# A change to a kernel

A Trainium2 kernel in raw Bass. Each change is traced through the code before it is run; then its result is given, and at the end why.

## The inputs

From the reference program:

~~~python
D_MODEL = 1024
BATCH = 1
SEQ = 256
DEPTH = 1
CHUNK = 64
D_CONV = 512
CONV_WIDTH = 31
N_HEADS = 8
HEAD_DIM = 64
D_ATTN = N_HEADS * HEAD_DIM
D_MIX = D_CONV + D_ATTN
Q_BLOCK = 128
D_FF = 2816
EPS = 1e-6
N_IN = 2 * D_CONV + 3 * D_ATTN + N_HEADS
DEPTH_2 = 2
PLE_DIM = 256
N_A_LAYERS = DEPTH_2 // 2
N_B_LAYERS = DEPTH_2 - N_A_LAYERS
GDN_HEADS = 8
GDN_HEAD_DIM = 128
GDN_WIDTH = GDN_HEADS * GDN_HEAD_DIM
CONV_WIDTH_2 = 4
GDN_CHUNK = 64
SB_HEADS = 8
SB_HEAD_DIM = 128
SB_WIDTH = SB_HEADS * SB_HEAD_DIM
SB_BLOCK = 128
FFN_HIDDEN = -(-8 * D_MODEL // (3 * 256)) * 256
_drawn_inputs = setup_inputs
def setup_inputs(seed=0):
    out = dict(first_inputs(seed))
    for name, value in second_inputs(seed + 1).items():
        if name != "x":
            out[name + "_2"] = value
    return out
def setup_inputs(seed=0):
    import zlib
    import numpy as np
    out = dict(_drawn_inputs(seed))
    spreads = {}
    factors = {'conv_ln_b': 4.036,
     'ffn2_norm': 3.006,
     'ln_mix_2': 3.091,
     'ln_ffn_2': 3.456,
     'ln_ple_2': 8.0,
     'gdn_norm_2': 5.851,
     'kv_norm_2': 5.529,
     'k_norm_2': 8.0,
     'sb_q_norm_2': 8.0}
    for name, (base, spread) in spreads.items():
        noise = np.random.default_rng([zlib.crc32(name.encode()), seed]).standard_normal(out[name].shape)
        drawn = base * np.exp(spread * noise) if base else spread * noise
        out[name] = __import__('jax').numpy.asarray(drawn.astype(out[name].dtype))
    for name, factor in factors.items():
        out[name] = (out[name] * factor).astype(out[name].dtype)
    return out
~~~

## The kernel

This version passes the check below. Parts that the changes do not touch are left out, as marked.

~~~python
from contextlib import ExitStack
import math
import concourse.bass as bass
from concourse import mybir
F32 = mybir.dt.float32
F32R = mybir.dt.float32r
ALU = mybir.AluOpType
ACT = mybir.ActivationFunctionType
AX_X = mybir.AxisListType.X
P = 128
EPS = 1e-6
BIG = 1e30
def build_program(nc, a, out):
    SEQ, D = a["x"].shape[1:]
    NT = SEQ // P
    KD = D // P
    KF = a["ffn1_w2"].shape[1] // P
    NBLK = KF // 2
    DC = a["conv_b"].shape[1]
    CT = DC // P
    TAPS = a["conv_w"].shape[1]
# ... lines 22 to 24 left out
    H2 = a["gdn_a_log_2"].shape[1]
    HG = H2 // 4
# ... lines 27 to 30 left out
    RAW, SPLIT = 4, 4
    WARM = 11
    PE_TAPS = 6
    SLOT = 4 * 512
    slots, first = [], {}
    BESIDE = NBLK - 2
# ... lines 37 to 44 left out
    def stream_blocks(name, w, blocks):
        first[name] = len(slots)
        v = w.rearrange("(k p) n -> p k n", p=P)
        for c in blocks:
            for h in range(2):
                slots.append([(("rows", 4), v[:, 4 * h:4 * h + 4, c * 512:(c + 1) * 512])])
# ... lines 51 to 56 left out
    stream_wide("down0", a["ffn1_w2"][0])
    stream_blocks("mix", a["w_in"][0], (0, 1, 2, 3, 4))
    MIX_PAIRS = (2, 3, 0, 1)
# ... lines 60 to 66 stand in the diff
    stream_wide("ple_g0", a["ple_w_gate_2"][0])
    stream_blocks("kv", a["w_kv_2"], (0, 1))
    stream_blocks("sbq", a["sb_w_q_2"][0], (0, 1))
    stream_blocks("sbv", a["w_kv_2"], (2, 3))
# ... lines 71 to 87 left out
    with ExitStack() as ctx:
        def sb(name, shape, dt=F32):
            return ctx.enter_context(nc.sbuf_tensor(name, shape, dt))
        made = {}
        def sem(name):
            if name not in made:
# ... lines 94 to 100 stand in the diff
        }
        def did(name):
            return sem(next(engine for engine, names in ONCE.items() if name in names))
        def once(name):
            engine, names = next((engine, names) for engine, names in ONCE.items() if name in names)
            return sem(engine), names.index(name) + 1
        bank = [ctx.enter_context(nc.psum_tensor(f"bank{i}", [P, 512], F32)) for i in range(8)]
# ... lines 108 to 111 left out
        xs = sb("xs", [P, NT, D])
        with ExitStack() as lent:
            core_hi, core_lo = (lent.enter_context(nc.sbuf_tensor(n, [P, KD * SEQ], F32)) for n in ("core_hi", "core_lo"))
# ... lines 115 to 117 left out
        ident = sb("ident", [P, P])
        ones = sb("ones", [P, P])
        upto = sb("upto", [P, P])
# ... lines 121 to 133 left out
        narrow_g = sb("narrow_g", [P, KD, 2, 2 * H2], F32R)
        fold_m = sb("fold_m", [2 * H1, H1])
        fold_g = sb("fold_g", [4 * H2, 2 * H2])
        a_log = sb("a_log", [P, H2])
# ... lines 138 to 154 left out
        (u, gs, y, a_nat, ln_row, qz, kz, v1, mask1, mask_r, ident_r, diag, zf, zfe, lf, cumx, p2, pT1, nmx, rsum, rinv, yA,
         yst, yms, yrs, y_nat, flT, c_sums, c_nmean, c_ssq, c_var, c_rstd) = region([
# ... lines 157 to 163 left out
            ("rsum", [P, NT, H1], F32), ("rinv", [P, NT, H1], F32), ("yA", [P, NT, DC], F32),
            ("yst", [P, NT], F32), ("yms", [P, NT], F32), ("yrs", [P, NT], F32),
            ("y_nat", [P, NT, DC], F32), ("flT", [2 * H1, SEQ], F32), ("c_sums", [P, NT], F32), ("c_nmean", [P, NT], F32),
# ... lines 167 to 179 stand in the diff
        abT = dg[0:4 * H2, 0:2, :].rearrange("p a b -> p (a b)")
        vT = v_or_TU[:].rearrange("p (h t) -> p h t", h=H2)
        (vs, kn, xThi2, xTlo2, skT, sqT, sab, sq_s, smask, sbig, neg_tri, neg_one, kss, kms, krs) = region([
            ("vs", [P, NT, D], F32), ("kn", [P, NT, D], F32), ("xThi2", [P, KD, SEQ], F32R), ("xTlo2", [P, KD, SEQ], F32R),
            ("skT", [P, H2, SEQ], F32), ("sqT", [P, H2, SEQ], F32), ("sab", [P, H2, 384], F32), ("sq_s", [P, D], F32),
            ("smask", [P, 384], F32), ("sbig", [P, P], F32),
            ("neg_tri", [P, P], F32), ("neg_one", [P, P], F32), ("kss", [P, 2, NT, H2], F32), ("kms", [P, 2, NT, H2], F32),
            ("krs", [P, 2, NT, H2], F32)])
# ... lines 188 to 203 stand in the diff
        w_hi, w_lo, w_used = sem("w_hi"), sem("w_lo"), sem("w_used")
        def out_bank(t, h):
# ... lines 206 to 293 left out
        def _(act):
            split_to = [FIRST]
            steps = [0]
            def step(ins):
                steps[0] += 1
                ins.then_inc(sem("act_step"), 1)
                act.wait_ge(sem("act_step"), steps[0])
            def split(n):
                while split_to[0] < min(n, NSLOT):
                    w = split_to[0]
                    act.wait_ge(raw_in[w % RAW], arrived[w])
                    if w >= SPLIT:
                        act.wait_ge(w_used, w - SPLIT + 1)
                    act.activation(whi[w % SPLIT][:], raw[w % RAW][:], ACT.Copy).then_inc(w_hi, 1)
                    split_to[0] += 1
# ... lines 309 to 385 left out
            def mixer1():
# ... lines 387 to 394 left out
                def diagonals(taps):
                    for k in taps:
                        for c in range(CT):
                            ins = act.activation(diag[:, CT * k + c, :], ident[:], ACT.Copy,
                                                 scale=tap[:, c, TAPS - PE_TAPS + k:TAPS - PE_TAPS + k + 1])
# ... lines 400 to 436 left out
                for i in range(2):
                    for r in range(2):
                        row = slice((1 - r) * D1, (1 - r) * D1 + 1)
# ... lines 440 to 476 left out
                for t in range(NT):
                    act.wait_ge(sem("a_T"), t + 1)
                    act.activation(xThi[:, CT:KD, t * P:(t + 1) * P], bank[4 + t][:].rearrange("p (k c) -> p k c", k=4),
                                   ACT.Copy).then_inc(sem("a_hi"), 1)
                for t in range(NT):
                    act.wait_ge(sem("c_aff"), t + 1)
                    act.activation(aff[:, t, :], aff[:, t, :], ACT.Silu).then_inc(sem("c_silu"), 1)
                    act.wait_ge(sem("c_silu"), t + 1)
                    act.wait_ge(sem("c_ss"), t + 1)
                    act.activation(xs[:, t, 0:DC], aff[:, t, :], ACT.Square, accum_out=c_ssq[:, 1, t:t + 1]).then_inc(sem("c_rms"), 1)
                for t in range(NT):
                    act.wait_ge(sem("c_outT"), t + 1)
                    act.activation(xThi[:, 0:CT, t * P:(t + 1) * P], bank[t][:].rearrange("p (k c) -> p k c", k=4),
                                   ACT.Copy).then_inc(sem("c_hi"), 1)
                split(last_group("mix_out") + SPLIT)
# ... lines 492 to 513 stand in the diff
                        act.wait_ge(sem("g_ss"), 4)
                        step(act.activation(lkq[:].rearrange("p t h -> p (t h)"), bank[6][:, 0:4 * H2], ACT.Ln, bias=eps_col[:, 0:1]))
                        act.activation(lkq[:], lkq[:], ACT.Copy, scale=-0.5).then_inc(did("g_lkq"), 1)
                        act.wait_ge(*once("g_vec"))
                        act.activation(vec[:, CKS:CQS + 1, :, :], vec[:, ROWA:ROWQ + 1, :, :], ACT.Exp)
                        act.activation(vec[:, CVN:BETA + 1, :, :], vec[:, CVN:BETA + 1, :, :], ACT.Exp).then_inc(did("g_vexp"), 1)
                        for g in range(HG):
                            act.wait_ge(sem("g_kn"), g + 1)
                            act.activation(knat[:, 4 * g:4 * g + 4, :].rearrange("p h c -> p (h c)"), bank[4 + g][:], ACT.Copy)\
                                .then_inc(sem("g_knat"), 1)
                    act.wait_ge(w_used, s + 2 * b + 2)
                    if b:
                        act.wait_ge(sem("g_conv"), 4 * W4 * b)
                    for i in range(2):
# ... lines 528 to 538 stand in the diff
                    if b < 4:
                        step(ins)
                        if b:
                            act.wait_ge(sem("g_ss"), b)
# ... lines 543 to 556 stand in the diff
                def head_squares(t, g, head):
                    for h in range(4 * g, 4 * g + 4):
                        ins = act.activation(bv[:, 0, h * P:(h + 1) * P], head(h), ACT.Square, accum_out=oss[:, t, h:h + 1])
                    if g == HG - 1:
                        ins.then_inc(sem("g_oss"), 1)
                for g in range(HG):
                    act.wait_ge(sem("r_vn"), g + 1)
                    act.activation(VN[g][:].rearrange("p h c -> p (h c)"), bank[g][:], ACT.Copy).then_inc(sem("r_vn_in"), 1)
# ... lines 565 to 573 left out
                    act.activation(VN[g][:].rearrange("p h c -> p (h c)"), bank[6 + g][:], ACT.Copy).then_inc(sem("r_vn_in"), 1)
# ... lines 575 to 699 left out
            norm(4, 2, "gdn", before=lambda t: norm_sum(FINAL, t, sem("x_ready"), 2 * 2 + t + 1))
# ... lines 701 to 715 left out
        def _(pool):
            steps = [0]
            def step(ins):
                steps[0] += 1
                ins.then_inc(sem("pool_step"), 1)
                pool.wait_ge(sem("pool_step"), steps[0])
# ... lines 722 to 763 left out
            def mixer2():
# ... lines 765 to 773 left out
                pool.wait_ge(w_used, first["gdn"])
                pool.memset(u4[:, :, 0:PAD4], 0.0).then_inc(did("g_zero"), 1)
# ... lines 776 to 787 left out
                step(ins)
                for i, v in enumerate(views):
                    b = 2 ** (i + 1)
# ... lines 791 to 809 stand in the diff
                norm(7)
                pool.wait_ge(w_used, first["kv"])
# ... lines 812 to 834 left out
        def _(dve):
            split_to = [FIRST]
            steps = [0]
            def step(ins):
                steps[0] += 1
                ins.then_inc(sem("dve_step"), 1)
                dve.wait_ge(sem("dve_step"), steps[0])
            def split(n):
                while split_to[0] < min(n, NSLOT):
                    w = split_to[0]
                    dve.wait_ge(w_hi, split_done(w))
                    dve.tensor_tensor(wlo[w % SPLIT][:], raw[w % RAW][:], whi[w % SPLIT][:].bitcast(F32),
                                      ALU.subtract).then_inc(w_lo, 1)
                    split_to[0] += 1
# ... lines 849 to 928 left out
            def mixer1():
                s = first["mix"]
                taps = [0]
                def convolve(n):
                    for k in range(taps[0], min(taps[0] + n, TAPS - PE_TAPS)):
                        for c in range(CT):
                            src = u[:, c, k:k + SEQ]
# ... lines 936 to 1009 left out
                for t in range(NT):
                    dve.wait_ge(sem("c_hi"), t + 1)
                    dve.tensor_tensor(xTlo[:, 0:CT, t * P:(t + 1) * P], bank[t][:].rearrange("p (k c) -> p k c", k=4),
                                      xThi[:, 0:CT, t * P:(t + 1) * P].bitcast(F32), ALU.subtract).then_inc(sem("c_lo"), 1)
            def by_head(v, t, g):
                return vec[:, v, t, 4 * g:4 * g + 4].unsqueeze(2).broadcast_to([P, 4, P])
            def mixer2():
                s = first["gdn"]
                def log_decay():
                    dve.wait_ge(*once("g_ab"))
                    z7 = bank[7][:, SEQ:SEQ + 4 * H2].rearrange("p (t h) -> p t h", t=NT)
                    dve.tensor_tensor(zab[:, :, 0:H2], z7[:, :, 0:H2], dt_bias[:].unsqueeze(1).broadcast_to([P, NT, H2]), ALU.add)
                    step(dve.tensor_copy(zab[:, :, H2:], z7[:, :, H2:]))
                    dve.scalar_tensor_tensor(out=eab[:], in0=zab[:], scalar=-1.0, in1=zab[:], op0=ALU.mult, op1=ALU.min)\
                       .then_inc(did("g_z"), 1)
                    dve.wait_ge(*once("g_ln"))
                    dve.scalar_tensor_tensor(out=gl[:, :, H2:], in0=zab[:, :, H2:], scalar=0.0, in1=eab[:, :, H2:],
                                             op0=ALU.min, op1=ALU.subtract)
                    step(dve.scalar_tensor_tensor(out=gl[:, :, 0:H2], in0=zab[:, :, 0:H2], scalar=0.0, in1=eab[:, :, 0:H2],
                                                  op0=ALU.max, op1=ALU.add))
# ... lines 1030 to 1047 stand in the diff
                    if b == 5:
                        dve.wait_ge(*once("g_lkq"))
                        dve.wait_ge(*once("g_cum_in"))
# ... lines 1051 to 1057 left out
                        dve.tensor_tensor(vec[:, ROWA], vec[:, TMP], lk, ALU.add).then_inc(did("g_vec"), 1)
                    dve.wait_ge(sem("g_u"), b + 1)
                    if b:
                        dve.wait_ge(*y4_free(b))
                    for k in range(W4):
                        for c in range(4):
                            w, src = tap4[:, 4 * b + c, k:k + 1], u4[:, c, k:k + SEQ]
                            if k == 0:
                                ins = dve.tensor_scalar(y4[:, c, :], src, w, None, ALU.mult)
                            else:
                                dve.wait_ge(sem("g_conv"), 4 * (W4 * b + k - 1) + c + 1)
# ... lines 1069 to 1113 stand in the diff
                        dve.wait_ge(sem("i_Y"), n + q + 1)
                        dve.tensor_tensor(Y[q].rearrange("p (h i j) -> p h i j", h=4, j=b),
# ... lines 1116 to 1126 stand in the diff
                            if l < 5:
                                ins = dve.transpose(U[q - 1].rearrange("p h c -> p (h c)"), T[q - 1].rearrange("p h c -> p (h c)"))
                            else:
# ... lines 1130 to 1145 stand in the diff
                    dve.tensor_tensor(R2[g][:], bv[:, 1, g * 512:(g + 1) * 512].rearrange("p (h c) -> p h c", h=4), TQ[g][:],
                                      ALU.subtract).then_inc(sem("r_r"), 1)
                def gated(t, head):
# ... lines 1149 to 1290 left out
        def _(pe):
            xT, hT, pT, xT2 = (xThi, xTlo), (hThi, hTlo), (pThi, pTlo), (xThi2, xTlo2)
# ... lines 1293 to 1317 left out
            def wide(name, src, ready=None, middle=None, pairs=None, order=None, k_ready=None, ready_t=None):
# ... lines 1319 to 1321 left out
                for i, t in order:
# ... lines 1323 to 1333 left out
                    ins = rows(s + i, t, src, k0, 2, [out_bank(t, 0), out_bank(t, 1)], i == 0, i == n - 1)
                    if t == NT - 1:
# ... lines 1336 to 1342 stand in the diff
                seen = set()
                for h, t in order:
                    if h == 0 and k_ready:
                        k_ready(t)
                    if h not in seen:
                        pe.wait_ge(w_lo, split_done(s + h))
# ... lines 1349 to 1362 stand in the diff
                        if h == 0 and k_ready:
# ... lines 1364 to 1369 stand in the diff
                                off = (c % 2) * SEQ
                                ins = passes(banks[c // 2][:, off + tok.start:off + tok.stop],
                                             [x[:, at:at + P] for x in ring(s + h)],
                                             [x[:, 4 * h + k, tok] for x in src],
                                             t == 0 and h == 0 and k == 0 and c % 2 == 0, h == 1 and k == 3)
                        if t == len(tiles) - 1:
                            ins.then_inc(w_used, 1)
            def narrow_cols(psum, weights, n):
                for k in range(KD):
                    both = weights[:, k].rearrange("p i n -> p (i n)")
                    pe.matmul(psum[0:2 * n, 0:SEQ], both, xThi[:, k, :], start=k == 0, stop=False, skip_group_check=True)
                    ins = pe.matmul(psum[0:n, 0:SEQ], weights[:, k, 0, :], xTlo[:, k, :], start=False, stop=k == KD - 1,
                                    skip_group_check=True)
                return ins
# ... lines 1384 to 1387 left out
            def tile_ready(name):
                def ready(t):
                    if t:
                        turn_T(name, t)
                    turned(name, t)
                return ready
            def ffn(f):
# ... lines 1395 to 1427 left out
                for j in range(2 if f else 0, NBLK):
# ... lines 1429 to 1433 left out
                    block_rows(up_slot(f, j), xT, [bank[2 * (j % 2) + t] for t in range(NT)],
                               k_ready=tile_ready("n0") if j == 0 else None, tilewise=j == 0, done0="ffn_mm0",
                               free=(lambda t: pe.wait_ge(sem("ffn_h"), 2 * (NBLK * f + j - 2) + t + 1)) if j >= 2 else None)
# ... lines 1437 to 1461 left out
            def mixer1():
# ... lines 1463 to 1485 left out
                for j in range(H1 // 2):
                    for t in range(NT):
                        off = (j % 2) * SEQ + t * P
# ... lines 1489 to 1492 left out
                def scores(h):
# ... lines 1494 to 1496 left out
                    for t in range(NT):
                        c = slice(0, P) if t == 0 else slice(P, 384)
                        d = slice(0, P) if t == 0 else slice(2 * P, 384)
                        pe.matmul(S_[:, c], qz[:, h, t * P:(t + 1) * P], kz[:, h, 0:P * (t + 1)], start=t == 0, stop=False,
                                  skip_group_check=True)
# ... lines 1502 to 1539 left out
                for t in range(NT):
                    for c in range(CT):
                        ins = pe.matmul(bank[t][:, c * P:(c + 1) * P], y[:, c, t * P:(t + 1) * P], ident[:], start=False, stop=True,
                                        skip_group_check=True)
# ... lines 1544 to 1564 left out
            def mixer2():
                s = first["gdn"]
                def squares(b):
                    pe.wait_ge(sem("g_sq"), b + 1)
                    for c in range(4):
                        for t in range(NT):
                            col = t * 2 * H2 + 4 * b + c
                            ins = pe.matmul(bank[6][:, col:col + 1], sq4[:, c, t * P:(t + 1) * P], ones[:, 0:1], start=True, stop=True)
                    ins.then_inc(sem("g_ss"), 1)
# ... lines 1574 to 1593 stand in the diff
                        for g in range(HG):
# ... lines 1595 to 1626 stand in the diff
                    for q in range(UNITS):
                        pe.wait_ge(*((sem("i_T0"), q + 1) if l == 1 else (sem("i_T"), n + q + 1 - UNITS)))
                        for h in range(4):
# ... lines 1630 to 1644 stand in the diff
                    for h in range(4):
                        ins = pe.matmul(psum[:, h * P:(h + 1) * P], lhs(h), rhs(h), start=True, stop=True)
# ... lines 1647 to 1655 stand in the diff
                for g in range(HG):
                    pe.wait_ge(sem("r_vne"), g + 1)
                    heads(bank[4 + g], lambda h: knat[:, 4 * g + h, :], lambda h: VNE[g][:, h, :]).then_inc(sem("r_S"), 1)
                for g in range(1, HG):
                    first_out(g)
                pe.wait_ge(sem("i_T"), UNITS * 6)
                for g in range(HG):
                    pe.wait_ge(sem("r_S_in"), g + 1)
                    heads(bank[6 + g], lambda h: qkT[:, H2 + 4 * g + h, last], lambda h: S[:, 4 * g + h, :]).then_inc(sem("r_kS"), 1)
                for g in range(HG):
                    heads(bank[g], lambda h: qkT[:, 4 * g + h, last], lambda h: S[:, 4 * g + h, :]).then_inc(sem("r_qS"), 1)
                for g in range(HG):
                    pe.wait_ge(sem("r_r"), g + 1)
                    heads(bank[6 + g], lambda h: U[HG + g][:, h, :], lambda h: R2[g][:, h, :]).then_inc(sem("r_vn"), 1)
                turn_T("gdn", 0)
                for g in range(HG):
                    pe.wait_ge(sem("r_vn_in"), HG + g + 1)
# ... lines 1673 to 1846 left out
~~~

## The check

Each version is built for the chip and then run in the instruction-level simulator with its race detector on. The run must end, and the outputs must be finite and agree with the reference within bounds. A version can fail by a data race, a semaphore race, a deadlock, NaN or inf, wrong values, a read of memory that it has not written, or a refusal by the build. The simulator fills memory that was never written with NaN and refuses most reads of bytes that still belong to an earlier tile. The race detector takes semaphore waits and drains, with what follows from them, as order. Queue order serves between TensorE's matmuls and transposes, except in the row-tile case below; on another engine it does not order a compute instruction's write after an earlier compute instruction's read, whatever the distance. It also counts as data races, when nothing orders them, two engines on one PSUM bank and 32-partition quadrant, reads included; two matmuls from different row tiles of one tiling mode into one bank and quadrant; and two Pool instructions in which different Q7 cores both read or both write the same 16 partitions, the cores being counted from each operand's start partition. A wait on an engine's compute instruction covers its earlier compute instructions. Most reads of SBUF or PSUM bytes last written under another tensor's name are refused, padding included.

## Change 1, to the kernel above

~~~diff
--- before.py
+++ after.py
@@ -60,7 +60,7 @@
     stream_wide("mix_out", a["w_out"][0], MIX_PAIRS)
     stream_gate_up("up1", a["ffn2_w13"][0])
     stream_wide("down1", a["ffn2_w2"][0])
-    stream_blocks("gdn", a["gdn_w_in_2"][0], (6, 7, 0, 1, 2, 3, 4, 5))
+    stream_blocks("gdn", a["gdn_w_in_2"][0], (6, 0, 1, 2, 3, 4, 5, 7))
     stream_wide("gdn_out", a["gdn_w_out_2"][0])
     stream_gate_up("up2", a["ffn_w_in_2"][0], 0)
     stream_wide("down2", a["ffn_w_out_2"][0])
@@ -94,7 +94,7 @@
                 made[name] = ctx.enter_context(nc.semaphore(name))
             return made[name]
         ONCE = {
-            "act_once": ("narrow_hi", "m_a", "m_flT", "m_diag0", "m_sig", "m_ln", "m_q", "m_cum_in", "m_diag1", "m_k", "m_cumT_in", "m_v", "g_abT", "g_ln", "g_cum_in", "g_lkq", "g_vexp"),
+            "act_once": ("narrow_hi", "m_a", "m_flT", "m_diag0", "m_sig", "m_ln", "m_q", "m_cum_in", "m_diag1", "m_k", "m_cumT_in", "m_v", "g_abT", "g_ln", "g_cum_in", "g_mask_r", "g_lkq", "g_vexp"),
             "pe_once": ("setup_T", "m_flx", "m_aT", "m_fl", "m_cum", "m_cumT", "g_abx", "g_ab", "g_cum"),
             "dve_once": ("m_tap", "narrow_lo", "m_u", "m_z", "m_lf", "g_z", "g_g", "g_vec", "s_qg"),
             "pool_once": ("consts", "folds", "m_zero_u", "m_minus", "g_zero", "g_masks", "s_masks"),
@@ -167,13 +167,13 @@
             ("c_ssq", [P, 2, NT], F32), ("c_var", [P, 2, NT], F32), ("c_rstd", [P, 2, NT], F32)])
         LNG, LNB, ONG = range(3)
         aff = xs[:, :, DC:]
-        (qkT, sg, zab, eab, gl, lkq, vec, knat, bv, dg, dec, AT, QKT, pair, lvl, maskT, S, oss, oms, ors, v_or_TU, u4, y4,
+        (qkT, sg, zab, eab, gl, lkq, vec, knat, bv, dg, dec, AT, QKT, pair, lvl, maskT, gident_r, gmask_r, S, oss, oms, ors, v_or_TU, u4, y4,
          sq4) = region(
             [("qkT", [P, 2 * H2, SEQ], F32), ("sg", [P, NT, D], F32), ("zab", [P, NT, 2 * H2], F32),
              ("eab", [P, NT, 2 * H2], F32), ("gl", [P, NT, 2 * H2], F32), ("lkq", [P, NT, 2 * H2], F32),
              ("vec", [P, 10, NT, H2], F32), ("knat", [P, H2, P], F32), ("bv", [P, NT, D], F32),
              ("dg", [P, 4, P], F32), ("dec", [P, 4, P], F32), ("AT", [P, HG, 4, P], F32),
-             ("QKT", [P, HG, 4, P], F32), ("pair", [P, P], F32), ("lvl", [P, 5, 64], F32), ("maskT", [P, P], F32), ("S", [P, H2, P], F32),
+             ("QKT", [P, HG, 4, P], F32), ("pair", [P, P], F32), ("lvl", [P, 5, 64], F32), ("maskT", [P, P], F32), ("gident_r", [P, P], F32R), ("gmask_r", [P, P], F32R), ("S", [P, H2, P], F32),
              ("oss", [P, NT, H2], F32), ("oms", [P, NT, H2], F32), ("ors", [P, NT, H2], F32),
              ("v_or_TU", [P, H2 * SEQ], F32), ("u4", [P, 4, PAD4 + SEQ], F32), ("y4", [P, 4, SEQ], F32),
              ("sq4", [P, 4, SEQ], F32)])
@@ -188,16 +188,17 @@
         def units(flat, n):
             return [flat[:, i * 512:(i + 1) * 512].rearrange("p (h c) -> p h c", h=4) for i in range(n)]
         flat = {name: x.rearrange("p a b -> p (a b)") for name, x in
-                (("u4", u4[:]), ("y4", y4[:]))}
-        tu0, tu1, a1, qk1 = units(v_or_TU, 2 * HG), units(core_hi, 2 * HG), units(core_lo, HG), units(flat["y4"], HG)
-        T, U = tu0[:HG] + tu1[:HG], tu0[HG:] + tu1[HG:]
-        A_, QK = [AT[:, g] for g in range(HG)] + a1, [QKT[:, g] for g in range(HG)] + qk1
+                (("xs", xs[:]), ("u4", u4[:]), ("y4", y4[:]))}
+        v0, c0, c1, x0, qk1 = (units(v_or_TU, HG), units(core_hi, 2 * HG), units(core_lo, HG), units(flat["xs"], 2 * HG),
+                               units(flat["y4"], HG))
+        A_, QK = [AT[:, g] for g in range(HG)] + x0[:HG], [QKT[:, g] for g in range(HG)] + qk1
+        U, T = x0[HG:] + c0[:HG], [dg[:]] + c0[HG:] + c1[:1]
         Y = [flat["u4"][:, i * 256:(i + 1) * 256] for i in range(2 * HG)]
         UNITS = NT * HG
         vn = sq4[:, 0:2, :].rearrange("p a t -> p (a t)").rearrange("p (h c) -> p h c", h=4)
         vne = sq4[:, 2:4, :].rearrange("p a t -> p (a t)").rearrange("p (h c) -> p h c", h=4)
-        DG, DEC = (dg, vn), (dec, vne)
-        VN, VNE, R2, TQ = (vn, T[0]), (vne, T[1]), (dg, dec), units(flat["u4"], HG)
+        DEC = (dec, vne)
+        VN, VNE, R2, TQ = (vn, v0[0]), (vne, v0[1]), (dg, dec), units(flat["u4"], HG)
         o2 = xs
         G_, GL, ROWA, ROWQ, COL, CKS, CQS, CVN, BETA, TMP = range(10)
         raw_in = [sem(f"raw_in{i}") for i in range(RAW)]
@@ -492,22 +493,28 @@
             def mixer2():
                 s = first["gdn"]
                 split(s + 1 + SPLIT)
-                for b in range(2):
-                    split(s + 2 * b + 1 + SPLIT)
-                    act.wait_ge(w_used, s + 2 * b + 2)
-                    for t in range(NT):
-                        ins = act.activation(sg[:, t, b * 512:(b + 1) * 512], bank[2 * b + t][:], ACT.Silu)
-                    ins.then_inc(sem("g_gate"), 1)
-                    if b == 0:
-                        act.wait_ge(*once("g_abx"))
-                        act.activation(abT, bank[7][0:4 * H2, 0:SEQ], ACT.Copy).then_inc(did("g_abT"), 1)
-                    split(s + 2 * b + 2 + SPLIT)
-                    if b == 0:
-                        act.wait_ge(*once("g_z"))
-                        act.activation(a_log[:], a_log[:], ACT.Exp)
-                        step(act.activation(eab[:], eab[:], ACT.Exp))
-                        act.activation(eab[:], eab[:], ACT.Ln, bias=1.0).then_inc(did("g_ln"), 1)
-                s += 4
+                act.wait_ge(w_used, s + 2)
+                for t in range(NT):
+                    ins = act.activation(sg[:, t, 0:512], bank[t][:], ACT.Silu)
+                ins.then_inc(sem("g_gate"), 1)
+                act.wait_ge(*once("g_abx"))
+                act.activation(abT, bank[7][0:4 * H2, 0:SEQ], ACT.Copy).then_inc(did("g_abT"), 1)
+                split(s + 2 + SPLIT)
+                act.wait_ge(*once("g_z"))
+                act.activation(a_log[:], a_log[:], ACT.Exp)
+                step(act.activation(eab[:], eab[:], ACT.Exp))
+                act.activation(eab[:], eab[:], ACT.Ln, bias=1.0).then_inc(did("g_ln"), 1)
+                def decay(n):
+                    q = n % UNITS
+                    t, g = q // HG, q % HG
+                    act.wait_ge(sem("g_row"), n + 1)
+                    if n >= 2:
+                        act.wait_ge(sem("g_AQ"), n - 1)
+                    for h in range(4):
+                        ins = act.activation(DEC[n % 2][:, h, :], bank[4 + n % 2][:, h * P:(h + 1) * P], ACT.Exp,
+                                             bias=vec[:, COL, t, 4 * g + h:4 * g + h + 1])
+                    ins.then_inc(sem("g_dec"), 1)
+                s += 2
                 for b in range(6):
                     split(s + 2 * b + 1 + SPLIT)
                     if b == 5:
@@ -528,11 +535,19 @@
                         ins = act.activation(u4[:, 2 * i:2 * i + 2, PAD4:], bank[2 * (b % 2) + i][:].rearrange("p (c t) -> p c t", c=2),
                                              ACT.Copy)
                     ins.then_inc(sem("g_u"), 1)
-                    if b == 0:
+                    if b == 1:
                         act.wait_ge(*once("g_cum"))
                         act.activation(vec[:, G_:GL + 1, :, :].rearrange("p v t h -> p (v t h)"), bank[7][:, 320:320 + 4 * H2], ACT.Copy)\
                         .then_inc(did("g_cum_in"), 1)
+                        act.wait_ge(*once("g_masks"))
+                        act.activation(gident_r[:], ident[:], ACT.Copy)
+                        act.activation(gmask_r[:], maskT[:], ACT.Copy).then_inc(did("g_mask_r"), 1)
+                    if b == 5:
+                        decay(0)
                     split(s + 2 * b + 2 + SPLIT)
+                    if b == 5:
+                        for n in range(1, UNITS):
+                            decay(n)
                     act.wait_ge(sem("g_conv"), 4 * W4 * (b + 1))
                     dst = qkT[:, 4 * b:4 * b + 4, :] if b < 4 else vT[:, 4 * (b - 4):4 * (b - 4) + 4, :]
                     ins = act.activation(dst, y4[:], ACT.Silu)
@@ -543,14 +558,23 @@
                         act.activation(sq4[:], dst, ACT.Square).then_inc(sem("g_sq"), 1)
                     else:
                         ins.then_inc(sem("g_v"), 1)
+                act.wait_ge(w_used, s + 14)
+                for t in range(NT):
+                    ins = act.activation(sg[:, t, 512:], bank[t][:], ACT.Copy)
+                ins.then_inc(sem("g_gate"), 1)
+                for n in range(UNITS, 2 * UNITS):
+                    decay(n)
+                split(s + 14 + SPLIT)
+                act.wait_ge(sem("g_gate"), 2)
+                act.activation(sg[:, :, 512:], sg[:, :, 512:], ACT.Silu).then_inc(sem("g_silu"), 1)
+                act.wait_ge(*once("g_vexp"))
                 for q in range(UNITS):
                     t, g = q // HG, q % HG
-                    for i in range(2):
-                        act.wait_ge(sem("g_decm"), 2 * q + i + 1)
-                        for h in range(4):
-                            ins = act.activation(DEC[i][:, h, :], DEC[i][:, h, :], ACT.Exp,
-                                                 bias=vec[:, COL, t, 4 * g + h:4 * g + h + 1])
-                        ins.then_inc(sem("g_dec"), 1)
+                    act.wait_ge(sem("g_vn"), q + 1)
+                    for h in range(4):
+                        ins = act.activation(bv[:, t, (4 * g + h) * P:(4 * g + h + 1) * P], bank[4 + q][:, h * P:(h + 1) * P], ACT.Copy,
+                                             scale=vec[:, BETA, t, 4 * g + h:4 * g + h + 1])
+                    ins.then_inc(sem("g_bv"), 1)
                 for q in range(UNITS):
                     act.wait_ge(sem("i_Y"), UNITS * 5 + q + 1)
                     act.activation(Y[q][64:], bank[q][64:, 0:256], ACT.Copy).then_inc(sem("i_Y6"), 1)
@@ -791,19 +815,6 @@
                     ins = select(v, ALU.is_ge, 0.0, 2 * b - 1, [[2 * b, 64 // b], [0, b]], -1)
                 ins.then_inc(did("g_masks"), 1)
                 pool.wait_ge(*once("g_zero"))
-                def diagonal(n):
-                    q, i = n // 2, n % 2
-                    t, g = q // HG, q % HG
-                    pool.tensor_tensor(DG[i][:], ident[:].unsqueeze(1).broadcast_to([P, 4, P]),
-                                       vec[:, ROWA + i, t, 4 * g:4 * g + 4].unsqueeze(2).broadcast_to([P, 4, P]),
-                                       ALU.mult).then_inc(sem("g_dg"), 1)
-                pool.wait_ge(*once("g_vec"))
-                pool.wait_ge(sem("g_ss"), 4)
-                diagonal(0)
-                diagonal(1)
-                for n in range(2, 2 * UNITS):
-                    pool.wait_ge(sem("g_row"), n - 1)
-                    diagonal(n)
                 for t in range(NT):
                     root(ors[:, t, :], oms[:, t, :], oss[:, t, :], P, ("g_oss", "g_ors"), t + 1)
             def mixer3():
@@ -1030,18 +1041,33 @@
                     dve.scalar_tensor_tensor(out=gl[:, :, 0:H2], in0=gl[:, :, 0:H2], scalar=-1.0,
                                              in1=a_log[:].unsqueeze(1).broadcast_to([P, NT, H2]), op0=ALU.mult, op1=ALU.mult)\
                        .then_inc(did("g_g"), 1)
-                split(s + 1 + SPLIT)
-                for b in range(2):
-                    split(s + 2 * b + 1 + SPLIT)
-                    dve.wait_ge(sem("g_gate"), b + 1)
+                def gate_gain(b):
                     for t in range(NT):
                         v = sg[:, t, b * 512:(b + 1) * 512].rearrange("p (h c) -> p h c", h=4)
                         dve.tensor_tensor(v, v, head_gain[:, GDNG:GDNG + 1, :].broadcast_to([P, 4, P]), ALU.mult)\
                            .then_inc(sem("g_sg"), 1)
-                    split(s + 2 * b + 2 + SPLIT)
-                    if b == 0:
-                        log_decay()
-                s += 4
+                def decayed(n):
+                    dve.wait_ge(sem("g_dec"), n + 1)
+                    dve.wait_ge(sem("g_kq"), n + 1)
+                    if n == UNITS + HG:
+                        dve.wait_ge(sem("g_v"), 2)
+                    dve.tensor_tensor((A_ + QK)[n], bank[6 + n % 2][:].rearrange("p (h c) -> p h c", h=4), DEC[n % 2][:], ALU.mult)\
+                       .then_inc(sem("g_AQ"), 1)
+                def paired(q):
+                    dve.wait_ge(sem("g_AQ"), q + 1)
+                    dve.tensor_tensor(U[q], A_[q], pair[:].unsqueeze(1).broadcast_to([P, 4, P]), ALU.mult).then_inc(sem("i_pair"), 1)
+                def unit_diagonal(q):
+                    dve.wait_ge(sem("i_pair"), q + 1)
+                    dve.tensor_tensor(U[q], U[q], ident[:].unsqueeze(1).broadcast_to([P, 4, P]), ALU.add).then_inc(sem("i_one"), 1)
+                def first_T(q):
+                    dve.wait_ge(sem("i_one"), q + 1)
+                    dve.transpose(T[q].rearrange("p h c -> p (h c)"), U[q].rearrange("p h c -> p (h c)")).then_inc(sem("i_T0"), 1)
+                split(s + 1 + SPLIT)
+                dve.wait_ge(sem("g_gate"), 1)
+                gate_gain(0)
+                split(s + 2 + SPLIT)
+                log_decay()
+                s += 2
                 dve.wait_ge(*once("g_zero"))
                 for b in range(6):
                     split(s + 2 * b + 1 + SPLIT)
@@ -1069,45 +1095,28 @@
                                 ins = dve.scalar_tensor_tensor(out=y4[:, c, :], in0=src, scalar=w, in1=y4[:, c, :],
                                                                op0=ALU.mult, op1=ALU.add)
                             ins.then_inc(sem("g_conv"), 1)
+                        if b == 5 and k in (1, 3):
+                            decayed(k // 2)
                     split(s + 2 * b + 2 + SPLIT)
                 dve.wait_ge(*once("g_masks"))
-                def masked(n):
-                    dve.wait_ge(sem("g_row"), n + 1)
-                    if n >= 2:
-                        dve.wait_ge(sem("g_AQ"), n - 1)
-                    dve.tensor_tensor(DEC[n % 2][:], bank[n % 4][:].rearrange("p (h c) -> p h c", h=4),
-                                      maskT[:].unsqueeze(1).broadcast_to([P, 4, P]), ALU.add).then_inc(sem("g_decm"), 1)
-                masked(0)
-                for n in range(2 * UNITS):
-                    if n + 1 < 2 * UNITS:
-                        masked(n + 1)
-                    dve.wait_ge(sem("g_dec"), n + 1)
-                    if n == 2 * HG:
-                        dve.wait_ge(sem("g_v"), 2)
-                    dve.wait_ge(sem("g_kq"), n + 1)
-                    dve.tensor_tensor((QK if n % 2 else A_)[n // 2], bank[4 + n % 4][:].rearrange("p (h c) -> p h c", h=4),
-                                      DEC[n % 2][:], ALU.mult).then_inc(sem("g_AQ"), 1)
-                dve.wait_ge(*once("g_vexp"))
-                for q in range(UNITS):
-                    t, g = q // HG, q % HG
-                    dve.wait_ge(sem("g_vn"), q + 1)
-                    dve.tensor_tensor(bv[:, t, g * 512:(g + 1) * 512].rearrange("p (h c) -> p h c", h=4),
-                                      bank[q][:].rearrange("p (h c) -> p h c", h=4), by_head(BETA, t, g), ALU.mult)\
-                       .then_inc(sem("g_bv"), 1)
-                for q in range(UNITS + 2):
-                    if q < UNITS:
-                        if q == 0:
-                            dve.wait_ge(sem("g_bv"), UNITS)
-                        dve.tensor_tensor(U[q], A_[q], pair[:].unsqueeze(1).broadcast_to([P, 4, P]), ALU.mult)\
-                           .then_inc(sem("i_pair"), 1)
-                    if 0 <= q - 1 < UNITS:
-                        dve.wait_ge(sem("i_pair"), q)
-                        dve.tensor_tensor(U[q - 1], U[q - 1], ident[:].unsqueeze(1).broadcast_to([P, 4, P]), ALU.add)\
-                           .then_inc(sem("i_one"), 1)
-                    if 0 <= q - 2:
-                        dve.wait_ge(sem("i_one"), q - 1)
-                        dve.transpose(T[q - 2].rearrange("p h c -> p (h c)"), U[q - 2].rearrange("p h c -> p (h c)"))\
-                           .then_inc(sem("i_T0"), 1)
+                decayed(2)
+                paired(0)
+                paired(1)
+                unit_diagonal(0)
+                first_T(0)
+                unit_diagonal(1)
+                decayed(3)
+                dve.wait_ge(w_used, s + 14)
+                first_T(1)
+                paired(2)
+                paired(3)
+                unit_diagonal(2)
+                first_T(2)
+                decayed(4)
+                unit_diagonal(3)
+                first_T(3)
+                decayed(5)
+                decayed(6)
                 for l in range(1, 6):
                     b, n = 2 ** l, UNITS * (l - 1)
                     for q in range(UNITS):
@@ -1116,11 +1125,13 @@
                                           bank[q][:].rearrange("p (h i j) -> p h i j", h=4, j=2 * b)[:, :, :, 0:b],
                                           lvl[:, l - 1, :].rearrange("p (i j) -> p i j", j=b).unsqueeze(1).broadcast_to([P, 4, 64 // b, b]),
                                           ALU.mult).then_inc(sem("i_Y_in"), 1)
+                    if l == 1:
+                        decayed(7)
                     for q in range(UNITS + 1):
                         if q < UNITS:
                             v = T[q].rearrange("p h (i j) -> p (h i) j", j=2 * b)[:, :, 0:b]
                             dve.wait_ge(sem("i_Z"), n + q + 1)
-                            dve.tensor_tensor(v, v, bank[4 + q][:, 0:256].rearrange("p (n j) -> p n j", j=b), ALU.subtract)\
+                            dve.tensor_tensor(v, v, bank[q][:, 0:256].rearrange("p (n j) -> p n j", j=b), ALU.subtract)\
                                .then_inc(sem("i_T"), 1)
                         if q:
                             dve.wait_ge(sem("i_T"), n + q)
@@ -1130,16 +1141,20 @@
                                 for r in (0, 64):
                                     ins = dve.transpose(U[q - 1][r:r + 32, :, r + 32:r + 64], T[q - 1][r + 32:r + 64, :, r:r + 32])
                             ins.then_inc(sem("i_U"), 1)
+                split(s + 14 + SPLIT)
                 for q in range(UNITS):
                     dve.wait_ge(sem("i_Z"), UNITS * 5 + q + 1)
-                    dve.tensor_tensor(U[q][0:64, :, 64:], U[q][0:64, :, 64:], bank[4 + q][0:64, 0:256].rearrange("p (h c) -> p h c", h=4),
+                    dve.tensor_tensor(U[q][0:64, :, 64:], U[q][0:64, :, 64:], bank[q][0:64, 0:256].rearrange("p (h c) -> p h c", h=4),
                                       ALU.subtract)\
                        .then_inc(sem("i_T"), 1)
-                dve.wait_ge(sem("g_sg"), 4)
                 for g in range(HG):
                     dve.wait_ge(sem("r_vn_in"), g + 1)
                     dve.tensor_tensor(VNE[g][:], VN[g][:], by_head(CVN, 0, g), ALU.mult)\
                        .then_inc(sem("r_vne"), 1)
+                dve.wait_ge(sem("g_silu"), 1)
+                gate_gain(1)
+                dve.wait_ge(sem("g_sg"), 4)
+                dve.wait_ge(sem("g_bv"), UNITS)
                 for g in range(HG):
                     dve.wait_ge(sem("r_kS"), g + 1)
                     step(dve.tensor_tensor(TQ[g][:], bank[6 + g][:].rearrange("p (h c) -> p h c", h=4), by_head(CKS, 1, g), ALU.mult))
@@ -1336,7 +1351,7 @@
                         ins.then_inc(w_used, 1)
                     elif i == n - 1:
                         ins.then_inc(sem("wide_mm0"), 1)
-            def block_rows(s, src, banks, k_ready=None, tilewise=False, done0=None, free=None, halfway=None):
+            def block_rows(s, src, banks, k_ready=None, tilewise=False, done0=None, free=None, beside=None):
                 order = [(h, t) for h in range(2) for t in range(NT)]
                 if tilewise:
                     order.sort(key=lambda x: x[1])
@@ -1349,14 +1364,14 @@
                         seen.add(h)
                     if h == 0 and free:
                         free(t)
-                    if halfway and (h, t) == (1, 0):
-                        halfway()
+                    if beside:
+                        beside(h, t)
                     ins = rows(s + h, t, src, 4 * h, 4, [banks[t]], h == 0, h == 1)
                     if h == 1 and t == 0 and done0:
                         ins.then_inc(sem(done0), 1)
                     if t == NT - 1:
                         ins.then_inc(w_used, 1)
-            def block_cols(s, src, banks, k_ready=None):
+            def block_cols(s, src, banks, k_ready=None, halfway=None):
                 tiles = [slice(0, SEQ)] if k_ready is None else [slice(t * P, (t + 1) * P) for t in range(NT)]
                 for t, tok in enumerate(tiles):
                     for h in range(2):
@@ -1364,6 +1379,8 @@
                             k_ready(t)
                         if t == 0:
                             pe.wait_ge(w_lo, split_done(s + h))
+                        if h and halfway:
+                            halfway()
                         for k in range(4):
                             for c in range(4):
                                 at = k * 512 + c * P
@@ -1574,20 +1591,21 @@
                 def gate_logits():
                     pe.wait_ge(*once("g_abT"))
                     folded(bank[7], SEQ, abT, fold_g, 2 * H2).then_inc(did("g_ab"), 1)
-                for b in range(2):
-                    block_rows(s + 2 * b, xT, [bank[2 * b], bank[2 * b + 1]], k_ready=tile_ready("n4") if b == 0 else None,
-                               tilewise=b == 0, halfway=gate_logits if b else None)
+                block_rows(s, xT, [bank[0], bank[1]], k_ready=tile_ready("n4"), tilewise=True)
+                narrow_cols(bank[7], narrow_g, 2 * H2).then_inc(did("g_abx"), 1)
+                s += 2
+                for b in range(6):
                     if b == 0:
-                        narrow_cols(bank[7], narrow_g, 2 * H2).then_inc(did("g_abx"), 1)
-                pe.wait_ge(*once("g_g"))
-                for t in range(NT):
-                    pe.matmul(bank[7][:, 320 + t * H2:320 + (t + 1) * H2], upto[:], gl[:, t, 0:H2], start=True, stop=True)
-                    ins = pe.matmul(bank[7][:, 336 + t * H2:336 + (t + 1) * H2], ones[:], gl[:, t, 0:H2], start=True, stop=True)
-                ins.then_inc(did("g_cum"), 1)
-                s += 4
-                for b in range(6):
-                    pe.wait_ge(*((sem("g_gate"), b + 1) if b < 2 else (sem("g_u"), b - 1)))
-                    block_cols(s + 2 * b, xT, [bank[2 * (b % 2)], bank[2 * (b % 2) + 1]])
+                        pe.wait_ge(sem("g_gate"), 1)
+                    if b >= 2:
+                        pe.wait_ge(sem("g_u"), b - 1)
+                    block_cols(s + 2 * b, xT, [bank[2 * (b % 2)], bank[2 * (b % 2) + 1]], halfway=None if b else gate_logits)
+                    if b == 1:
+                        pe.wait_ge(*once("g_g"))
+                        for t in range(NT):
+                            pe.matmul(bank[7][:, 320 + t * H2:320 + (t + 1) * H2], upto[:], gl[:, t, 0:H2], start=True, stop=True)
+                            ins = pe.matmul(bank[7][:, 336 + t * H2:336 + (t + 1) * H2], ones[:], gl[:, t, 0:H2], start=True, stop=True)
+                        ins.then_inc(did("g_cum"), 1)
                     if 1 <= b <= 4:
                         squares(b - 1)
                     if b == 4:
@@ -1595,32 +1613,42 @@
                             for h in range(4):
                                 ins = pe.transpose(bank[4 + g][:, h * P:(h + 1) * P], qkT[:, H2 + 4 * g + h, 0:P], ident[:])
                             ins.then_inc(sem("g_kn"), 1)
-                pe.wait_ge(sem("g_knat"), HG)
-                pe.wait_ge(sem("g_u"), 6)
-                for n in range(2 * UNITS):
-                    q, i = n // 2, n % 2
+                def decay(n):
+                    q, i = n % UNITS, n // UNITS
                     t, g = q // HG, q % HG
                     tok = slice(t * P, (t + 1) * P)
-                    pe.wait_ge(sem("g_dg"), n + 1)
-                    if n >= 4:
-                        pe.wait_ge(sem("g_AQ"), n - 3)
-                    pe.matmul(bank[n % 4][:], ones[:], DG[i][:].rearrange("p h c -> p (h c)"), start=True, stop=True)\
-                      .then_inc(sem("g_row"), 1)
-                    off = H2 if i == 0 else 0
+                    row, kq = bank[4 + n % 2], bank[6 + n % 2]
+                    if n >= 2:
+                        pe.wait_ge(sem("g_dec"), n - 1)
+                    pe.matmul(row[:].rearrange("p (h c) -> p h c", h=4), gident_r[:], gmask_r[:].unsqueeze(1).broadcast_to([P, 4, P]),
+                              start=True, stop=False, skip_group_check=True)
                     for h in range(4):
-                        ins = pe.matmul(bank[4 + n % 4][:, h * P:(h + 1) * P], qkT[:, H2 + 4 * g + h, tok],
-                                        qkT[:, off + 4 * g + h, tok], start=True, stop=True)
+                        ins = pe.matmul(row[:, h * P:(h + 1) * P], vec[:, ROWA + i, t, 4 * g + h:4 * g + h + 1].broadcast_to([P, P]),
+                                        ident[:], start=False, stop=True, skip_group_check=True)
+                    ins.then_inc(sem("g_row"), 1)
+                    if n >= 2:
+                        pe.wait_ge(sem("g_AQ"), n - 1)
+                    off = 0 if i else H2
+                    for h in range(4):
+                        ins = pe.matmul(kq[:, h * P:(h + 1) * P], qkT[:, H2 + 4 * g + h, tok], qkT[:, off + 4 * g + h, tok],
+                                        start=True, stop=True)
                     ins.then_inc(sem("g_kq"), 1)
+                def values(q):
+                    t, g = q // HG, q % HG
+                    pe.wait_ge(sem("g_AQ"), 2 * UNITS)
+                    for h in range(4):
+                        ins = pe.transpose(bank[4 + q][:, h * P:(h + 1) * P], vT[:, 4 * g + h, t * P:(t + 1) * P], ident[:])
+                    ins.then_inc(sem("g_vn"), 1)
+                pe.wait_ge(sem("g_knat"), HG)
+                pe.wait_ge(*once("g_vec"))
+                pe.wait_ge(*once("g_mask_r"))
+                pe.wait_ge(sem("g_u"), 5)
+                block_rows(s + 12, xT, [bank[0], bank[1]], beside=lambda h, t: decay(NT * h + t))
+                for n in range(UNITS, 2 * UNITS):
+                    decay(n)
+                pe.wait_ge(sem("g_u"), 6)
+                pe.wait_ge(sem("g_gate"), 2)
                 pe.wait_ge(sem("g_v"), 2)
-                for q in range(UNITS):
-                    t, g = q // HG, q % HG
-                    pe.wait_ge(sem("g_decm"), UNITS + q + 1)
-                    for h in range(4):
-                        ins = pe.transpose(bank[q][:, h * P:(h + 1) * P], vT[:, 4 * g + h, t * P:(t + 1) * P], ident[:])
-                    ins.then_inc(sem("g_vn"), 1)
-                pe.wait_ge(sem("g_AQ"), 2 * UNITS)
-                for i in range(6):
-                    pe.matmul(bank[7][:], ident[:], sg[:, 0, 0:512], start=True, stop=True)
                 for l in range(1, 7):
                     b, n = 2 ** l, UNITS * (l - 1)
                     k = slice(0, P if l < 6 else 64)
@@ -1630,15 +1658,18 @@
                             c = slice(0, P if l < 6 else 64)
                             ins = pe.matmul(bank[q][:, h * c.stop:(h + 1) * c.stop], A_[q][k, h, :], T[q][k, h, c], start=True, stop=True)
                         ins.then_inc(sem("i_Y"), 1)
+                    if l in (2, 3):
+                        for q in range(HG):
+                            values(HG * (l - 2) + q)
                     for q in range(UNITS):
                         pe.wait_ge(*((sem("i_one"), q + 1) if l == 1 else (sem("i_U"), n + q + 1 - UNITS)))
                         pe.wait_ge(*((sem("i_Y_in"), n + q + 1) if l < 6 else (sem("i_Y6"), q + 1)))
                         for h in range(4):
                             c = slice(h * 64, (h + 1) * 64)
                             if l < 6:
-                                ins = pe.matmul(bank[4 + q][:, c], U[q][:, h, :], Y[q][:, c], start=True, stop=True)
+                                ins = pe.matmul(bank[q][:, c], U[q][:, h, :], Y[q][:, c], start=True, stop=True)
                             else:
-                                ins = pe.matmul(bank[4 + q][0:64, c], Y[q][64:, c], U[q][64:, h, 64:], start=True, stop=True)
+                                ins = pe.matmul(bank[q][0:64, c], Y[q][64:, c], U[q][64:, h, 64:], start=True, stop=True)
                         ins.then_inc(sem("i_Z"), 1)
                 last = slice(P, 2 * P)
                 def heads(psum, lhs, rhs):
@@ -1647,9 +1678,11 @@
                     return ins
                 for g in range(HG):
                     pe.wait_ge(sem("i_T"), UNITS * 5 + g + 1)
+                    pe.wait_ge(sem("g_bv"), g + 1)
                     heads(bank[g], lambda h: U[g][:, h, :], lambda h: bv[:, 0, (4 * g + h) * P:(4 * g + h + 1) * P])\
                         .then_inc(sem("r_vn"), 1)
                 def first_out(g):
+                    pe.wait_ge(sem("i_T"), UNITS * 5 + 2 + g + 1)
                     pe.wait_ge(sem("r_vn_in"), g + 1)
                     heads(bank[2 + g], lambda h: QK[g][:, h, :], lambda h: VN[g][:, h, :]).then_inc(sem("r_o"), 1)
                 first_out(0)
~~~

### Trace

1. Hunks in order, with NT=2, HG=2, UNITS=4, P=128.
 - The `gdn` stream becomes blocks 6, 0–5, 7.
 - `g_mask_r` enters `act_once`.
 - The region gains `gident_r` and `gmask_r`, 512 B each.
 - `T`, `U`, `A_`, `DEC`, `VN`, `VNE` move among xs, core_hi, core_lo, dg and v_or_TU.
 - ACT: one early gate block, `decay(n)`, mask copies, late gate, and bv scaling from bank[4+q].
 - Pool loses `diagonal`.
 - DVE: `decayed`, `paired`, `unit_diagonal` and `first_T` are interleaved; Z is read from bank[q].
 - PE: `beside` and `halfway` hooks, a mask+row accumulation, `values` in banks 4–7, Z into bank[q], and new waits on `g_bv` and `i_T`.

2. Counter order. `once` takes a position in the tuple, so the ACT increments must occur as listed. ACT issues g_abT, g_ln, then at b=1 g_cum_in and g_mask_r, then at b=5 g_lkq and g_vexp, which matches. PE issues g_abx, then g_ab from `halfway`, then g_cum at b=1. `if h and halfway` fires once, since `tiles` has one entry without `k_ready`.

3. Slots. Let F = first["gdn"] and s = F+2 after `s += 2`. Gate block 7 sits in s+12 and s+13, the fifteenth and sixteenth slots, so `w_used, s + 14` means every projection is done. At b=5 ACT splits below s+15. Slot s+14 needs w_used ≥ s+11, met by b=5's first half, which waits on `g_u` 4. DVE splits to the same point and frees PE for `s + 12`. `split(s + 14 + SPLIT)` comes after w_used s+14 on ACT, so slot s+17 can proceed. The streams do not stall.

4. Early gate deadlock? PE in b=0's second half waits g_abT. ACT gives it after w_used F+2 and g_abx, both earlier on PE. DVE `log_decay` waits g_ab from that hook, g_z leads to g_ln, then g_g, and PE waits g_g only after block 1's matmuls. Block 1's slots F+4 and F+5 were split by `split(s + 2 + SPLIT)` with the old s, before `log_decay`. No cycle.

5. Decay, first trips. PE waits g_knat 2, g_vec, g_mask_r, g_u 5; `decay(0)` writes banks 4 and 6 and `decay(1)` banks 5 and 7. Bank 4/5 readers end at g_knat. Bank 6's reader (the Ln) and bank 7's reader (the cum copy) precede g_lkq and g_cum_in, on which DVE waited before g_vec. Banks 0 and 1 are free at g_u 5, because b=4 used them and b=5 uses 2 and 3.
 ACT `decay(0)` follows g_u 6 and needs g_row 1. DVE after conv k=1 needs g_dec 1 and g_kq 1, giving g_AQ 1. ACT `decay(1)` follows `split(s+16)`, whose slot s+15 needs w_used s+12, already waited. DVE at k=3 gets g_dec 2.

6. Middle trips. PE n=2 waits g_dec 1 before bank 4 and g_AQ 1 before bank 6; ACT n=2 waits g_AQ 1 before rewriting `dec`. At n=3 all three use 2. ACT then waits g_conv 96, which DVE completes without needing n=2. DVE's `decayed(2)` and `decayed(3)` need g_dec 3 and 4, given before that wait.
 For n=4, ACT first needs w_used s+14; PE reaches it after n=3's waits (g_dec 2, g_AQ 2). PE n=4 needs g_dec 3 and g_AQ 3.
 For n=7: PE needs g_dec 6 and g_AQ 6, and DVE runs `decayed(5)` and `(6)` before level 1. `decayed(7)` comes after level 1's Y reads, and PE's level-1 Y needs only i_T0, g_u, g_gate and g_v. No cycle.

7. Is the row arithmetic the same? The f32r matmul gives identity times mask, the mask itself, with start set over the whole bank. Each following fp32 matmul has lhsT `vec[..].broadcast_to([P, P])` and rhs `ident`, so out[m,n] = vec[n], the value that `ones` by `DG` gave. It adds because the bits were set by the first. Visible entries have mask 0; the others should go to zero under Exp. Both f32r operands are written as F32R by ACT, 512 columns fill one bank, and step 0 in the free dimension is an ordinary pattern. Copy with a pointer scale already appears in `diagonals`.

8. Storage. `U[0:2]` are xs columns 1024–2047, `A_[2:4]` xs 0–1023. The PE's reads of the normalised input for n4 precede the decay matmuls, and `decayed(2)` waits g_kq 3 after them. core_hi or core_lo may hold xThi/xTlo (that line is left out); `T[1]`, `U[2]`, `U[3]`, `T[2]`, `T[3]` are written only after `dve.wait_ge(w_used, s + 14)`, so the last `rows` reads are done. `T[0]` is dg, whose abT was read before g_ab, on which DVE waited.
 `QK[2]`, `QK[3]` are y4: n=6 waits g_v 2, after the last Silu read. `DEC[1]` overlays sq4, whose PE readers finish at g_ss 4, waited by ACT at b=5. Y overlays u4; PE waited g_v 2, which follows all conv completions, before i_Y.

9. Does Z in Y's bank collide? Z for q waits i_Y_in of q, after DVE read bank[q]; the next Y waits i_T of q, after DVE read Z. At l=6 Y uses rows 0–63 and Z rows 64–127 of the array into one bank. Z waits `i_Y6`, which ACT raises after waiting i_Y, so a semaphore orders them. `r_vn` waits i_T 21 and 22; `first_out` now waits 23 and 24 for banks 2 and 3.

10. Values. PE waits g_AQ 8 before banks 4–7, and g_AQ 8 implies g_dec 8, ending ACT's row reads. ACT bv copies follow its own wait on g_vexp. PE's r_vn waits g_bv 1 and 2, which frees banks 4 and 5 for r_S. Are banks 6 and 7 free for r_kS? PE has waited r_vn_in, raised by ACT after all four bv copies, so yes. VN[1] and VNE[1] overwrite vT after r_vn, hence after the transposes. CVN on DVE lost its g_vexp wait, yet r_vn_in from ACT follows g_vexp.

11. Late gate: ACT copies banks 0 and 1 after w_used s+14, waits its own g_gate 2, and Silu raises g_silu before `gate_gain(1)`. g_sg reaches 4. PE's level-1 Y waits g_gate 2 before banks 0 and 1.

12. Removed blocks. Pool's waits on g_vec and g_ss guarded only `diagonal`; `root` is passed g_oss. The bank 7 filler matmuls go. `paired`, `unit_diagonal` and `first_T` wait on g_AQ, i_pair and i_one in q order.

13. Space grows by 1024 B if this region is the largest; the total cannot be formed, since several allocations and `region` are left out. That is the main uncertainty besides y4_free, also unseen.

14. Forecast: no fault follows from the printed lines. The riskiest new access is `first_T(1)` into core_hi while the late gate block may still read it, closed by `dve.wait_ge(w_used, s + 14)`. A pass is expected.

Verdict before the run: it passes the check (chance of passing: 84 in 100).

### Result

The version passed the check. It also gave the right result on a Trainium2 chip.

## Why change 1 passed

A near version failed with a data race:

~~~text
PsumBankConflict: PSUM bank conflict (core 0): PE WRITE(bank2) and the earlier DVE READ(bank2) both use PSUM bank 2, partitions 0-31, and nothing orders them: the earlier instruction is DVE instruction #554 and engine PE is only synchronized with DVE instructions through #553.
Prior Instruction I-3688 : DVE TensorTensor wait:S[i_Z]>=23 out=[dt.float32@core_hi_set+64:[[2048, 64], [128, 4], [1, 64]]] in=[dt.float32@core_hi_set+64:[[2048, 64], [128, 4], [1, 64]], dt.float32@bank2_set:[[512, 64], [1, 256]]] op=AluOpType.subtract  update:S[i_T]++1
[cut]
~~~

From that version to this one:

~~~diff
--- before.py
+++ after.py
@@ -1683,4 +1683,5 @@
                         .then_inc(sem("r_vn"), 1)
                 def first_out(g):
+                    pe.wait_ge(sem("i_T"), UNITS * 5 + 2 + g + 1)
                     pe.wait_ge(sem("r_vn_in"), g + 1)
                     heads(bank[2 + g], lambda h: QK[g][:, h, :], lambda h: VN[g][:, h, :]).then_inc(sem("r_o"), 1)
~~~

The weakest place is the reuse of PSUM banks after the inversion. The change moves the `Z` product from `bank[4 + q]` to `bank[q]`, so DVE's last subtraction for q=2 and q=3 now reads banks 2 and 3. `first_out` then writes `bank[2 + g]`, the same banks.

With `UNITS` = 4, those reads raise `i_T` to 23 and 24. The line `pe.wait_ge(sem("i_T"), UNITS * 5 + 2 + g + 1)` waits for exactly 23 and 24.

The near version lacks it. Before `first_out(0)` PE waits `i_T` 21 and 22, and `r_vn_in`, which ACT raises after `r_vn`; none of these covers the q=2 subtraction. The message names that DVE instruction, with `S[i_Z]>=23`, reading bank2, and puts PE's order one DVE instruction short: through #553, not #554.

The older kernel read `Z` in banks 4 to 7, so different banks protected `first_out`. The rule is in the message and the Trainium skill's PSUM page: engines must be ordered per bank and 32-partition quadrant. On the chip, the page says such a collision raises an error and corrupts data; the near version on a chip is not run.

The trace in hindsight. Step 9 decided it: "`first_out` now waits 23 and 24 for banks 2 and 3" matches the reads for q=2 and q=3. Step 1 is false where it lists `DEC`, `VN` and `VNE` among the names that move: `DEC` stays `(dec, vne)`, and `v0[0]` and `v0[1]` are the same bytes of `v_or_TU` as the old `T[0]` and `T[1]`; this did no harm, and no step that the verdict rests on is false. Step 14 named another access as the riskiest, `first_T(1)` into core_hi, which `w_used, s + 14` closes. Steps 8, 13 rested partly on left-out lines (what core_hi and core_lo hold, and the space total) and `y4_free` was unseen; the passing run settles space and, for the simulator, those orders. The chip run gave the right result.

To carry over. When a product moves to other PSUM banks, list each bank's next writer on another engine and count whether its semaphore wait reaches the last reader of that very bank, not merely the preceding units.
